# A change to a kernel

A Trainium2 kernel in raw Bass. Each change is traced through the code before it is run; then its result is given, and at the end why.

## The inputs

From the reference program:

~~~python
D_MODEL = 2048
BATCH = 1
SEQ = 256
DEPTH = 1
MIX_WIDTH = D_MODEL
DIFF_WIDTH = MIX_WIDTH // 2
MLA_WIDTH = MIX_WIDTH - DIFF_WIDTH
DH_DIFF = 64
DV_DIFF = 2 * DH_DIFF
H_DIFF = DIFF_WIDTH // DV_DIFF
QK_NOPE = 128
QK_ROPE = 64
QK_HEAD = QK_NOPE + QK_ROPE
V_MLA = 128
H_MLA = MLA_WIDTH // V_MLA
Q_LORA = 512
KV_LORA = 256
ROPE_THETA = 10000.0
D_FF = ((8 * D_MODEL + 3 * 256 - 1) // (3 * 256)) * 256
REL_BUCKETS = 32
REL_MAX_DIST = 128
Q_BLOCK = 128
EPS = 1e-6
Q_DIFF_COLS = H_DIFF * 2 * DH_DIFF
K_DIFF_COLS = H_DIFF * 2 * DH_DIFF
V_DIFF_COLS = H_DIFF * DV_DIFF
IN_COLS = Q_DIFF_COLS + K_DIFF_COLS + V_DIFF_COLS + Q_LORA + KV_LORA + QK_ROPE
MIX_WIDTH_2 = D_MODEL
GROUP_WIDTH = MIX_WIDTH_2 // 4
HEAD_DIM = 128
N_HEADS_PER_MIXER = GROUP_WIDTH // HEAD_DIM
CHUNK = 128
SHORT_CONV = 3
CONFORMER_CONV = 31
POOL_WINDOWS = (2, 4, 8, 16)
POOL_GROUP = GROUP_WIDTH // len(POOL_WINDOWS)
D_FF_2 = ((8 * D_MODEL // 3 + 255) // 256) * 256
PLE_DIM = 256
def setup_inputs(seed=0):
    out = dict(first_inputs(seed))
    for name, value in second_inputs(seed + 1).items():
        if name != "x":
            out[name + "_2"] = value
    return out
def setup_inputs(seed=0):
    import zlib
    import numpy as np
    out = dict(_drawn_inputs(seed))
    spreads = {}
    factors = {'g_norm1': 8.0,
     'g_q_diff': 8.0,
     'g_k_diff': 8.0,
     'lambda_vecs': 8.0,
     'g_subln': 24.021,
     'g_q_a': 8.0,
     'g_kv_a': 8.0,
     'g_q_mla': 8.0,
     'g_k_mla': 8.0,
     'g_norm2': 7.48,
     'sgu_ln_g_2': 49.6,
     'sgu_ln_b_2': 200.0,
     'sgu_b_2': 37.192,
     'cf_conv_b_2': 86.373,
     'cf_ln_g_2': 200.0,
     'cf_ln_b_2': 200.0,
     'norm_ple_g_2': 200.0,
     'norm_mix_g_2': 5.242,
     'pool_w_2': 3.689,
     'pool_scale_2': 8.0,
     'norm_ffn_g_2': 8.0,
     'p_2': 8.0,
     'w_ple_gate_2': 8.0,
     'w_ple_proj_2': 8.0}
    for name, (base, spread) in spreads.items():
        noise = np.random.default_rng([zlib.crc32(name.encode()), seed]).standard_normal(out[name].shape)
        drawn = base * np.exp(spread * noise) if base else spread * noise
        out[name] = __import__('jax').numpy.asarray(drawn.astype(out[name].dtype))
    for name, factor in factors.items():
        out[name] = (out[name] * factor).astype(out[name].dtype)
    return out
~~~

## The kernel

This version passes the check below. Parts that the changes do not touch are left out, as marked.

~~~python
import math
from contextlib import ExitStack
import concourse.bass as bass
import numpy as np
from concourse import mybir
F32 = mybir.dt.float32
F32R = mybir.dt.float32r
I32 = mybir.dt.int32
ALU = mybir.AluOpType
ACT = mybir.ActivationFunctionType
AX = mybir.AxisListType
P = 128
S = 256
TT = S // P
D = 2048
KT = D // P
NW = 512
PK = 2
UP = KT // PK
DFF = 5632
FFN_STEPS = DFF // NW
RAW, SPLIT = 6, 3
HEADS = 8
DH = 64
NOPE, ROPE, QK = 128, 64, 192
VW = 128
LAMBDA_INIT = 0.8 - 0.6 * math.exp(-0.3 * 0)
EPS = 1e-6
REL_BUCKETS, REL_MAX_DIST = 32, 128
ADA = 4
QUARTERS = 4
ADA_GROUPS = ((0, 2, 0), (0, 2, 1), (0, 2, 2), (0, 2, 3), (3, 5, 0), (3, 5, 1), (2, 3, None), (5, 6, None))
ADA_FIRST = (0, 8, 16, 24, 32, 48, 64, 80, 96)
ADA_PIECES = ADA_FIRST[-1]
ADA_BANK = 7
G_SHIFT2, G_GATE = 4, 6
def ada_group(n):
    return next(g for g in range(len(ADA_GROUPS)) if n < ADA_FIRST[g + 1])
AHEAD = SPLIT
# ... lines 40 to 44 left out
    half = REL_BUCKETS // 2
# ... lines 46 to 56 left out
def pool_matrices():
    s, t = np.arange(S)[:, None], np.arange(S)[None, :]
    out = []
    for w in POOL_WINDOWS:
        inside = ((s <= t) & (s > t - w)).astype(np.float64)
# ... lines 62 to 68 stand in the diff
    for name, size in sizes:
        first[name] = n
        n += size
    return first, n
FIRST, PIECES = stages()
LO_DVE = FIRST["ffn1"] + UP
LO_MIX, LO_POOL = FIRST["in2"] + 6, FIRST["ffn2"] + UP
# ... lines 76 to 89 left out
        quarter, rest = p // (2 * IN1_QUARTERED), p % (2 * IN1_QUARTERED)
# ... lines 91 to 94 left out
def in1_width(p):
    return LAT_TAIL if in1_piece(p)[0] == 1 else NW
# ... lines 97 to 100 left out
LATE, LATE_TILES = 1, 4
MIX_TILES = [4 * g + k for g in MIX_ORDER for k in range(4)]
OUT2_PIECES = [(u, j) for first, end in ((0, 4), (4, 6), (6, 8)) for u in (0, 1) for j in range(first, end)] + \
# ... lines 104 to 109 stand in the diff
    if b in AUX["cols"][:QUARTERS]:
        return 6
# ... lines 112 to 114 left out
def build(nc, io):
    with ExitStack() as ctx:
        def sem(name):
            return ctx.enter_context(nc.semaphore(name))
        base = 16512
        def at(name, kb, shape, dt=F32):
            return nc.alloc_sbuf_tensor_at(name, shape, dt, offset=base + int(kb * 1024))
# ... lines 122 to 131 left out
        ident = at("ident", 108, [P, P])
# ... lines 133 to 144 left out
        ssq = at("ssq", 111, [P, 64])
# ... lines 146 to 151 stand in the diff
        row_sum = at("row_sum", 111.875, [P, 2, 4])
        row_inv = at("row_inv", 111.9375, [P, 2, 4])
        rope_k = at("rope_k", 112, [P, TT, ROPE])
        rope_rows = at("rope_rows", 112.5, [P, 4 * ROPE])
        gq_rope, gk_rope = rope_rows[:, 0:ROPE], rope_rows[:, ROPE:2 * ROPE]
        cs = rope_rows[:, 2 * ROPE:4 * ROPE].rearrange("p (t d) -> p t d", t=TT)
        ada_raw = at("ada_raw", 114, [P, ADA, D])
# ... lines 159 to 168 stand in the diff
        kv_mla = at("kv_mla", 80, [P, TT, HEADS, NOPE + VW])
        q_pe = at("q_pe", 96, [P, TT, HEADS, ROPE])
        k_pe = at("k_pe", 170, [P, TT, HEADS, ROPE])
        probs = at("probs", 176.75, [P, 2, 2, TT, S])
        mixed_t = at("mixed_t", 184.75, [P, 2, 2, S])
        qk_t = at("qk_t", 189, [P, 2, 2, S])
        pe_t = at("pe_t", 193, [P, 2, 2, S])
        mixed = at("mixed", 197, [P, 2, TT, S])
        bias = at("bias", 201, [P, 2, TT, S])
        turn = at("turn", 205, [P, 4, TT, ROPE // 2 * 2])
        rope_t = at("rope_t", 174, [P, 2, HEADS * ROPE // 2])
        stage = at("stage", 189, [P, 4, PK * S])
        mod_rows = at("mod_rows", 189, [P, 4, NW])
# ... lines 182 to 213 left out
        ps = ctx.enter_context(nc.psum_tensor("ps", [P, 8, NW], F32))
# ... lines 215 to 220 stand in the diff
        aux_filled, aux_drained = sem("aux_filled"), sem("aux_drained")
        stage_hi, stage_lo = sem("stage_hi"), sem("stage_lo")
        small_landed, x_landed, consts_ready = sem("small_landed"), sem("x_landed"), sem("consts_ready")
        gate_landed = sem("gate_landed")
        step = sem("step")
# ... lines 226 to 231 stand in the diff
        maxes, exps_done, mix_ready = sem("maxes"), sem("exps_done"), sem("mix_ready")
        mix_turned, mix_copied, pv_done, pv_read = sem("mix_turned"), sem("mix_copied"), sem("pv_done"), sem("pv_read")
        bias_landed = [sem("bias_landed0"), sem("bias_landed1")]
        bias_used = sem("bias_used")
        tanh_done, hidden_ready, hidden_turned = sem("tanh_done"), sem("hidden_ready"), sem("hidden_turned")
        hid_hi_ready, hid_lo_ready = sem("hid_hi_ready"), sem("hid_lo_ready")
        out_landed = sem("out_landed")
# ... lines 239 to 282 left out
        def sp_ffn(sp, piece, name, g_view, u_view, d_view, between=None):
# ... lines 284 to 307 left out
        def _(sp):
            def piece(p, slot, view, j, u, width=NW):
                if not isinstance(p, int) or p >= RAW:
# ... lines 311 to 326 stand in the diff
            def bias_load(h):
                for t in range(TT):
                    src = bass.AP(io["rel_bias"].tensor, h * P * 2 * S + S - 1 - t * P, [[2 * S - 1, P], [1, S]])
# ... lines 330 to 342 stand in the diff
            for m in range(RAW, 4 * UP):
                weights(FIRST["out1"] + m)
            sp_ffn(sp, piece, "ffn1", io["w_gate"], io["w_up"], io["w_down"])
# ... lines 346 to 484 left out
        def _(act):
            def split(p, slot, hi_slot, rounds, width=NW):
                act.wait_ge(raw_landed[slot], rounds)
                if not isinstance(p, int) or p >= SPLIT:
                    act.wait_ge(pieces_used, p - SPLIT + 1)
                act.activation(w_hi[:, hi_slot, :, 0:width], raw[:, slot, :, 0:width], ACT.Copy).then_inc(hi_ready, 1)
            def splits(a, b, width=NW):
                for p in range(a, min(b, PIECES)):
                    split(p, p % RAW, p % SPLIT, 16 * (p // RAW + 1), width)
# ... lines 494 to 541 left out
            for q in range(4):
                for t, done in enumerate((y_scaled, y_ready)):
                    act.activation(y[:, t, q * NW:(q + 1) * NW], x[:, t, q * NW:(q + 1) * NW], ACT.Copy,
# ... lines 545 to 551 stand in the diff
            def h1_hi(quarter):
                for k in (2 * quarter, 2 * quarter + 1):
                    act.wait_ge(h1_ready, k + 1)
                    act.activation(fm_hi[:, 2 * k:2 * k + 2, :], fm_t[:, 2 * k:2 * k + 2, :], ACT.Copy).then_inc(stage_hi, 1)
# ... lines 556 to 558 left out
            for g in range(QUARTERS):
                copy_rows(g, mod_rows[:, g, :])
                h1_hi(g)
                part_splits(6 * g + AHEAD, 6 * g + 6 + AHEAD)
# ... lines 563 to 594 stand in the diff
                    act.wait_ge(logits_done, n - 1)
# ... lines 596 to 598 left out
                    gains = (col_b[:, 73:74], col_b[:, 74:75])
# ... lines 600 to 606 stand in the diff
                comps = 2 if n < HEADS else 1
                if n >= HEADS + 2:
                    act.wait_ge(mix_turned, n - 1)
                for c in range(comps):
                    for t in range(TT):
                        k = 2 * c + t
# ... lines 613 to 619 stand in the diff
            def copy_mix(n):
                act.wait_ge(mix_turned, n + 1)
                if n >= 2:
# ... lines 623 to 633 stand in the diff
                if s + 1 < 2 * HEADS:
# ... lines 635 to 644 stand in the diff
                    n = s - 3
# ... lines 646 to 676 left out
        def pool_ffn(rests, rest_loop, name, first):
            f = FIRST[name]
            rests(f + first, f + 16 + AHEAD)
            rest_loop(f + 16 + AHEAD, FFN_STEPS - 1, 24)
            p = f + 16 + 24 * (FFN_STEPS - 1)
# ... lines 682 to 687 stand in the diff
                                   ALU.subtract).then_inc(lo_ready, 1)
            def rests(a, b, width=NW):
# ... lines 690 to 696 left out
            def ada(n):
                if n >= ADA:
                    pool.wait_ge(ada_used, n - ADA + 1)
                pool.dma_start(ada_raw[:, n % ADA, :], io["w_ada"][n]).then_inc(ada_landed[n % ADA], 16)
            for n in range(ADA):
                ada(n)
            pool.memset(ident[:, :], 0.0).then_inc(pool_step, 1)
            pool.memset(ones[:, :], 1.0).then_inc(consts_ready, 1)
            pool.memset(unit_gain[:, :], 1.0).then_inc(consts_ready, 1)
# ... lines 706 to 713 stand in the diff
            dve, link, aux, rsqrt = env["dve"], env["link"], env["aux"], env["rsqrt"]
            mean_to_rstd, x_norm, operand_lo, copy_unit = env["mean_to_rstd"], env["x_norm"], env["operand_lo"], env["copy_unit"]
# ... lines 716 to 958 left out
        def _(dve):
            counts = {"step": 0, "aux": 0, "stage": OPERANDS["cq"], "low": LO_MIX}
            def link(ins):
                counts["step"] += 1
                ins.then_inc(step, 1)
                dve.wait_ge(step, counts["step"])
# ... lines 965 to 969 left out
            def rsqrt(dst, src, tmp):
                link(dve.tensor_scalar(dst.bitcast(I32), src.bitcast(I32), 1, None, ALU.arith_shift_right))
                link(dve.tensor_scalar(dst.bitcast(I32), dst.bitcast(I32), -1, 0x5F3759DF, ALU.mult, ALU.add))
                for _ in range(3):
# ... lines 974 to 982 stand in the diff
                mean_to_rstd(2, D)
                dve.sem_inc(rstd_ready, 1)
# ... lines 985 to 1006 left out
            def h2_lo(k):
# ... lines 1008 to 1010 left out
                if k >= 4:
                    dve.wait_ge(stage_lo, counts["stage"] - 4)
# ... lines 1013 to 1016 left out
                dve.sem_inc(aux_drained, 1)
# ... lines 1018 to 1024 stand in the diff
            def modulation(half, shift, shift_bias, gain, scale_bias, norm_gain):
                bank = aux().rearrange("p (b q r) -> p q b r", b=4, q=4)
                cols = slice(8 * half, 8 * half + 8)
# ... lines 1028 to 1079 left out
            for k in range(8):
                bank = aux()
                dve.tensor_copy(fm_t[:, 2 * k:2 * k + 2, :].rearrange("p k t -> p (k t)"), bank).then_inc(aux_drained, 1)
# ... lines 1083 to 1086 left out
            link(dve.tensor_scalar(gsub[:, 0:HEADS], col_b[:, 70:71].to_broadcast([P, HEADS]), 1.0 - LAMBDA_INIT, None, ALU.mult))
            for a in range(2):
# ... lines 1089 to 1102 stand in the diff
            def latents():
                for t in range(TT):
# ... lines 1105 to 1119 left out
            def in1_evacuate(r):
                if r == 0:
                    copy_unit(0, in1_end(0), lambda t: lat[:, t, 0:NW], bank=IN1_BANKS[0])
                elif r == 1:
                    copy_unit(1, in1_end(1), lambda t: lat[:, t, NW:832], LAT_TAIL, bank=IN1_BANKS[1])
                    dve.wait_ge(unit_read, 2)
                    latents()
                else:
                    copy_unit(r, in1_end(r), lambda t: qkv[:, t, (r - 2) * NW:(r - 1) * NW], bank=IN1_BANKS[r])
# ... lines 1129 to 1135 stand in the diff
                    h1_operand(p // 6)
                for r in range(8):
# ... lines 1138 to 1144 left out
                if p == 54:
                    qk_sums(1)
                    dve.sem_inc(qkv_read, 1)
# ... lines 1148 to 1150 left out
                    qk_scale(0)
# ... lines 1152 to 1166 stand in the diff
                                                  accum_out=ssq[:, 32 + t:33 + t]))
                for t in range(TT):
                    last = dve.tensor_scalar(ssq[:, 16 + 8 * t:24 + 8 * t], ssq[:, 16 + 8 * t:24 + 8 * t], ssq[:, 32 + t:33 + t], None, ALU.add)
# ... lines 1170 to 1207 stand in the diff
                    ins.then_inc(bias_used, 1)
                    dve.wait_ge(bias_used, n + 1)
                    dve.tensor_reduce(row_max[:, q, 0:4], probs[:, q, :, :, :].rearrange("p c t k -> p (c t) k"), AX.X, ALU.max,
                                      negate=True).then_inc(maxes, 1)
# ... lines 1212 to 1218 stand in the diff
                if n >= 2:
# ... lines 1220 to 1242 left out
            for s in range(2 * HEADS + 2):
                if 1 <= s <= 2 * HEADS:
# ... lines 1245 to 1264 stand in the diff
                    rsqrt(rstd[:, 0:16], ssq[:, 0:16], rtmp[:, 0:16])
                if s in (13, 14):
                    t = s - 13
                    v = y[:, t, 0:1024].rearrange("p (h d) -> p h d", d=VW)
                    dve.tensor_tensor(v, v, spread(8 * t, VW), ALU.mult).then_inc(sub_ready, 1)
# ... lines 1270 to 1449 left out
        def _(pe):
# ... lines 1451 to 1472 left out
            def product(hi, lo, kts, p, banks, width=NW, like=None, operand_after=None, mixers=False, part=None):
                like = p if like is None else like
                for kt in part or range(kts):
                    piece = like + kt // PK
                    tile = MIX_TILES[kt] if mixers else kt
                    if mixers and kt % 4 == 0:
                        pe.wait_ge(part_lo, kt // 4 + 1)
                    if kt % PK == 0:
                        if operand_after is not None:
                            pe.wait_ge(stage_lo, operand_after + kt // 2 + 1)
                        by_dve, count = low_count(piece)
                        pe.wait_ge(lo_dve if by_dve else lo_ready, p + (kt // PK + count - piece))
                    wh, wl = w_hi[:, piece % SPLIT, kt % PK, 0:width], w_lo[:, piece % RAW, kt % PK, 0:width]
                    for t in range(TT):
                        h, l = hi[:, tile, t * P:(t + 1) * P], lo[:, tile, t * P:(t + 1) * P]
                        for k, (a, b) in enumerate(((h, wh), (l, wh), (h, wl))):
                            last = pe.matmul(banks[t][:, 0:width], a, b, start=kt == 0 and k == 0, stop=kt == kts - 1 and k == 2)
                    if kt % PK == PK - 1:
                        last.then_inc(pieces_used, 1)
            def unit(r, hi, lo, kts, p, width=NW, operand_after=None, mixers=False, part=None):
                if r >= 2 and (part is None or part.start == 0):
                    pe.wait_ge(unit_read, r - 1)
                product(hi, lo, kts, p, (ps[:, 2 * (r % 2), :], ps[:, 2 * (r % 2) + 1, :]), width, None, operand_after, mixers, part)
            def ada(n):
                group = ada_group(n)
                m, last_m = n - ADA_FIRST[group], ADA_FIRST[group + 1] - ADA_FIRST[group] - 1
                if n == 0:
# ... lines 1500 to 1506 stand in the diff
                                     ada_raw[:, n % ADA, q * NW:(q + 1) * NW], start=m == 0, stop=m == last_m)
                last.then_inc(ada_used, 1)
            def turn_columns(group):
                pe.wait_ge(rows_ready, group + 1)
                bank = fill()
                for b in range(4):
                    last = pe.transpose(bank[:, b * P:(b + 1) * P], mod_rows[:, group % 4, b * P:(b + 1) * P], ident[:, :])
                last.then_inc(aux_filled, 1)
# ... lines 1515 to 1534 left out
            for quarter in range(QUARTERS):
                for k in range(6):
# ... lines 1537 to 1540 left out
                    if p == 4:
                        pe.wait_ge(aux_drained, 8)
                    in1(p)
                if quarter < QUARTERS - 1:
                    for n in range(8 * quarter + 13, 8 * quarter + 16):
# ... lines 1546 to 1560 stand in the diff
                    turn_tiles(2, lambda kt, t: lat[:, t, kt * P:(kt + 1) * P])
# ... lines 1562 to 1578 stand in the diff
                    pe.wait_ge(qk_ready, 1)
# ... lines 1580 to 1587 stand in the diff
                            src = qkv[:, t, a * 1024 + n * P:a * 1024 + (n + 1) * P]
# ... lines 1589 to 1591 left out
                if n >= HEADS and n % 2 == 0:
                    h = n - HEADS
# ... lines 1594 to 1613 stand in the diff
                        rows = slice(n % 2 * ROPE, (n % 2 + 1) * ROPE)
# ... lines 1615 to 1630 left out
            def head_values(n):
# ... lines 1632 to 1637 stand in the diff
                        last = pe.matmul(ps[:, 5, t * VW:(t + 1) * VW], mixed_t[:, n % 2, k, t * P:(t + 1) * P], v,
# ... lines 1639 to 1653 stand in the diff
            pe.wait_ge(pv_read, 2 * HEADS)
            pe.wait_ge(rows_ready, G_GATE + 2)
# ... lines 1656 to 1674 left out
    for first, end, part in ADA_GROUPS:
# ... lines 1676 to 1694 left out
        rows = np.concatenate([v.reshape(-1, P) for v in group], axis=0)
# ... lines 1696 to 1713 left out
    arrays, io, given = {}, {}, {}
# ... lines 1715 to 1722 left out
        io[name] = nc.dram_tensor(f"in_{name}", a.shape, F32, kind="ExternalInput").ap()
# ... lines 1724 to 1727 left out
~~~

## The check

Each version is built for the chip and then run in the instruction-level simulator with its race detector on. The run must end, and the outputs must be finite and agree with the reference within bounds. A version can fail by a data race, a semaphore race, a deadlock, NaN or inf, wrong values, a read of memory that it has not written, or a refusal by the build. The simulator fills memory that was never written with NaN and refuses most reads of bytes that still belong to an earlier tile.

## Change 1, to the kernel above

~~~diff
--- before.py
+++ after.py
@@ -62,7 +62,7 @@
         out.append(inside / np.minimum(t + 1, w) - (s == t))
     return np.stack(out, axis=1).astype(np.float32)
 def stages():
-    sizes = (("in1", 8 * UP), ("q_b", 3 * 2), ("kv_b", 4), ("out1", 4 * UP),
+    sizes = (("in1", 8 * UP), ("kv_b", 4), ("q_b", 3 * 2), ("out1", 4 * UP),
              ("ffn1", FFN_STEPS * (2 * UP + 4 * 2)), ("in2", 8 * UP), ("out2", 4 * UP),
              ("ffn2", FFN_STEPS * (2 * UP + 4 * 2)), ("ple_p", 4), ("ple_g", 4 * UP))
     first, n = {}, 0
@@ -104,6 +104,12 @@
     [(u, j) for u in (2, 3) for j in range(UP)]
 OUT2_ENDS = (14, 16, 24, 32)
 LEAD = 4
+STREAM = [(8 + u, "kv_b", u, 1) for u in range(4)] + [(12 + u, "q_b", u, 2) for u in range(3)]
+AFTER_LOGITS = {0: 0, 1: 2, 2: 4, 3: 5, 4: 6}
+AT_END = {0: 1, 1: 3}
+STREAM_STEPS = 5
+def stream_end(k):
+    return FIRST["kv_b"] + sum(pieces for _, _, _, pieces in STREAM[:k + 1])
 AUX = {"cols": (8, 9, 10, 11, 15, 16), "cq": 12, "ckv": 14, "mix1": 17, "gate": 25, "gate2": 29, "h2": 33, "in2": 41, "conf": 49, "pool": 52, "pool_w": 54, "su": 60, "ffn2": 66, "p": 74, "ple": 75}
 OPERANDS = {"h1": 0, "cq": 8, "ckv": 10, "mix1": 11, "h2": 19}
 def aux_bank(b):
@@ -146,6 +152,7 @@
         rstd = at("rstd", 111.25, [P, 64])
         rtmp = at("rtmp", 111.5, [P, 64])
         x_sq, x_rstd, x_half, x_gate = ssq[:, 56:64], rstd[:, 56:58], rstd[:, 58:60], rstd[:, 60:62]
+        q_scale = rstd[:, 40:56].rearrange("p (t h) -> p t h", t=TT)
         lam = at("lam", 111.75, [P, 4])
         col_half = at("col_half", 111.78125, [P, 8])
         row_max = at("row_max", 111.8125, [P, 2, 4])
@@ -159,10 +166,10 @@
         gate2 = at("gate2", 114, [P, D])
         qkv = at("qkv", 146, [P, TT, 3072])
         lat = at("lat", 170, [P, TT, 832])
-        cq_hi = at("cq_hi", 176.75, [P, 4, S], F32R)
-        cq_lo = at("cq_lo", 180.75, [P, 4, S], F32R)
-        ckv_hi = at("ckv_hi", 184.75, [P, 2, S], F32R)
-        ckv_lo = at("ckv_lo", 186.75, [P, 2, S], F32R)
+        cq_hi = at("cq_hi", 193, [P, 4, S], F32R)
+        cq_lo = at("cq_lo", 102, [P, 4, S], F32R)
+        ckv_hi = at("ckv_hi", 106, [P, 2, S], F32R)
+        ckv_lo = at("ckv_lo", 170, [P, 2, S], F32R)
         lam_rows = at("lam_rows", 153, [P, 4, DH])
         lam_junk = at("lam_junk", 154, [P, DH])
         q_mla = at("q_mla", 68, [P, TT, HEADS, QK])
@@ -215,6 +222,7 @@
         raw_landed = [sem(f"raw_landed{i}") for i in range(RAW)]
         hi_ready, lo_ready, pieces_used = sem("hi_ready"), sem("lo_ready"), sem("pieces_used")
         ada_landed = [sem(f"ada_landed{i}") for i in range(ADA)]
+        gate_piece_landed = [sem(f"gate_piece_landed{i}") for i in range(ADA)]
         ada_used, rows_ready, c_ready = sem("ada_used"), sem("rows_ready"), sem("c_ready")
         gated, h1_ready, lo_dve = sem("gated"), sem("h1_ready"), sem("lo_dve")
         unit_read, down_read = sem("unit_read"), sem("down_read")
@@ -226,6 +234,7 @@
         sumsq_act, rstd_ready, y_scaled = sem("sumsq_act"), sem("rstd_ready"), sem("y_scaled")
         c_landed, c_tanh_ready = sem("c_landed"), sem("c_tanh_ready")
         lam_ready, lam_exp = sem("lam_ready"), sem("lam_exp")
+        mla_rstd, mla_step = sem("mla_rstd"), sem("mla_step")
         qkv_read, squares = sem("qkv_read"), sem("squares")
         lat_ready, qk_ready, mla_ready = sem("lat_ready"), sem("qk_ready"), sem("mla_ready")
         heads_turned, heads_copied, logits_done = sem("heads_turned"), sem("heads_copied"), sem("logits_done")
@@ -311,16 +320,16 @@
                     sp.wait_ge(pieces_used, p - RAW + 1)
                 sp.dma_start(raw[:, slot, :, 0:width], weight_tile(view, u, j, width)).then_inc(raw_landed[slot], 16)
             def weights(p):
-                if p < FIRST["q_b"]:
+                if p < FIRST["kv_b"]:
                     r, j = in1_piece(p)
                     u, width = IN1_ORDER[r], in1_width(p)
                     piece(p, p % RAW, io["w_in"], j, u, width)
-                elif p < FIRST["kv_b"]:
+                elif p < FIRST["q_b"]:
+                    u = p - FIRST["kv_b"]
+                    piece(p, p % RAW, io["w_kv_b"], 0, u)
+                elif p < FIRST["out1"]:
                     u, j = (p - FIRST["q_b"]) // 2, (p - FIRST["q_b"]) % 2
                     piece(p, p % RAW, io["w_q_b"], j, u)
-                elif p < FIRST["out1"]:
-                    u = p - FIRST["kv_b"]
-                    piece(p, p % RAW, io["w_kv_b"], 0, u)
                 else:
                     u, j = (p - FIRST["out1"]) // UP, (p - FIRST["out1"]) % UP
                     piece(p, p % RAW, io["w_out"], j, u)
@@ -330,13 +339,23 @@
                     sp.dma_start(bias[:, h % 2, t, :], src).then_inc(bias_landed[h % 2], 16)
             sp.dma_start(x[:, :, :], io["x"].rearrange("b (t p) d -> p (b t) d", p=P)).then_inc(x_landed, 16)
             sp.wait_ge(ada_used, 3)
-            for p in range(FIRST["out1"] + RAW):
+            def ada(n):
+                sp.wait_ge(ada_used, n - ADA + 1)
+                sp.dma_start(ada_raw[:, n % ADA, :], io["w_ada"][n]).then_inc(gate_piece_landed[n % ADA], 16)
+            for p in range(FIRST["kv_b"] + RAW):
+                if p == FIRST["kv_b"]:
+                    bias_load(0)
+                    bias_load(1)
                 weights(p)
-            bias_load(0)
-            bias_load(1)
-            for h in range(2, HEADS):
-                sp.wait_ge(bias_used, h - 1)
-                bias_load(h)
+            for h in range(2 * HEADS):
+                ada(ADA_FIRST[G_GATE] + 2 * h)
+                ada(ADA_FIRST[G_GATE] + 2 * h + 1)
+                if h + 2 < HEADS:
+                    sp.wait_ge(bias_used, h + 1)
+                    bias_load(h + 2)
+                if h < STREAM_STEPS:
+                    weights(FIRST["kv_b"] + RAW + 2 * h)
+                    weights(FIRST["kv_b"] + RAW + 2 * h + 1)
             sp.wait_ge(ada_used, ADA_PIECES)
             sp.dma_start(gate[:, :], bass.AP(io["b_ada"].tensor, 2 * D, [[0, P], [1, D]])).then_inc(gate_landed, 16)
             sp.dma_start(gate2[:, :], bass.AP(io["b_ada"].tensor, 5 * D, [[0, P], [1, D]])).then_inc(gate_landed, 16)
@@ -545,7 +564,7 @@
                                    scale=rstd[:, t:t + 1]).then_inc(done, 1)
             def part_splits(a, b):
                 for p in range(a, b):
-                    split(p, p % RAW, p % SPLIT, 16 * (p // RAW + 1), in1_width(p) if p < FIRST["q_b"] else NW)
+                    split(p, p % RAW, p % SPLIT, 16 * (p // RAW + 1), in1_width(p) if p < FIRST["kv_b"] else NW)
             def copy_rows(group, dst):
                 act.wait_ge(ada_used, ADA_FIRST[group + 1])
                 act.activation(dst, ps[:, ADA_BANK, :], ACT.Copy).then_inc(rows_ready, 1)
@@ -563,32 +582,22 @@
             part_splits(24 + AHEAD, 32 + AHEAD)
             operand_hi(cq_hi, col_b[:, 64:68], 2, AUX["cq"])
             operand_hi(ckv_hi, col_b[:, 68:70], 1, AUX["ckv"])
-            part_splits(32 + AHEAD, 48 + AHEAD)
+            part_splits(32 + AHEAD, 43 + AHEAD)
             copy_rows(G_SHIFT2, mod_rows[:, 0, :])
+            part_splits(43 + AHEAD, 48 + AHEAD)
             act.wait_ge(unit_read, 6)
             for t in range(TT):
                 act.activation(y[:, t, :], qkv[:, t, 0:2048], ACT.Square).then_inc(squares, 1)
             part_splits(48 + AHEAD, 64 + AHEAD)
-            act.wait_ge(unit_read, 8)
-            following = 64 + AHEAD
-            for u in range(7):
-                r = 8 + u
-                end = FIRST["q_b"] + 2 * u + 2 if u < 3 else FIRST["kv_b"] + u - 2
-                splits(following, min(74, end + AHEAD))
-                following = min(74, end + AHEAD)
-                act.wait_ge(pieces_used, end)
-                dst, n = (q_mla, u) if u < 3 else (kv_mla, u - 3)
-                for t in range(TT):
-                    last = act.activation(dst[:, t, :, :].rearrange("p h d -> p (h d)")[:, n * NW:(n + 1) * NW],
-                                          ps[:, 2 * (r % 2) + t, :], ACT.Copy)
+            copy_rows(G_SHIFT2 + 1, mod_rows[:, 1, :])
+            def copy_latent(k):
+                r, name, u, _ = STREAM[k]
+                act.wait_ge(pieces_used, stream_end(k))
+                dst = (q_mla if name == "q_b" else kv_mla)
+                for t in range(TT):
+                    last = act.activation(dst[:, t, :, :].rearrange("p h d -> p (h d)")[:, u * NW:(u + 1) * NW],
+                                          ps[:, 2 + t, :], ACT.Copy)
                 last.then_inc(unit_read, 1)
-                if u == 2:
-                    copy_rows(G_SHIFT2 + 1, mod_rows[:, 1, :])
-                if u == 3:
-                    act.wait_ge(unit_read, 11)
-                    act.wait_ge(qkv_read, 1)
-                    for t in range(TT):
-                        act.activation(y[:, t, 0:1536], q_mla[:, t, :, :].rearrange("p h d -> p (h d)"), ACT.Square).then_inc(squares, 1)
             def copy_heads(n):
                 act.wait_ge(heads_turned, n + 1)
                 if n >= 2:
@@ -600,7 +609,7 @@
                 for a in range(2):
                     last = act.activation(qk_t[:, n % 2, a, :], ps[:, 4, a * S:(a + 1) * S], ACT.Copy, scale=gains[a])
                 if n >= HEADS and n % 2 == 0:
-                    last = act.activation(pe_t[:, n // 2 % 2, :, :].rearrange("p a t -> p (a t)"), ps[:, 1, :], ACT.Copy)
+                    last = act.activation(pe_t[:, n // 2 % 2, :, :].rearrange("p a t -> p (a t)"), ps[:, 3, :], ACT.Copy)
                 last.then_inc(heads_copied, 1)
             def exps(n):
                 act.wait_ge(maxes, n + 1)
@@ -613,7 +622,7 @@
                         if n < HEADS:
                             src, scale = probs[:, n % 2, c, t, :], 1.0
                         else:
-                            src, scale = ps[:, 2 * (n % 2), t * S:(t + 1) * S], QK ** -0.5
+                            src, scale = ps[:, 2 * (n % 2), t * S:(t + 1) * S], q_scale[:, t, n - HEADS:n - HEADS + 1]
                         last = act.activation(probs[:, n % 2, c, t, :], src, ACT.Exp, bias=row_max[:, n % 2, k:k + 1],
                                               scale=scale, accum_out=row_sum[:, n % 2, k:k + 1])
                 last.then_inc(exps_done, 1)
@@ -623,11 +632,6 @@
                     act.wait_ge(pv_done, n - 1)
                 act.activation(mixed_t[:, n % 2, :, :].rearrange("p k t -> p (k t)"), ps[:, 6, :], ACT.Copy).then_inc(mix_copied, 1)
             copy_heads(0)
-            act.wait_ge(unit_read, 15)
-            act.wait_ge(qkv_read, 2)
-            for t in range(TT):
-                act.activation(y[:, t, 0:1024].rearrange("p (h d) -> p h d", h=HEADS), kv_mla[:, t, :, 0:NOPE], ACT.Square)\
-                   .then_inc(squares, 1)
             for s in range(2 * HEADS + 1):
                 if s == HEADS:
                     copy_rows(G_GATE, gate_rows[:, :])
@@ -635,10 +639,28 @@
                     copy_heads(s + 1)
                 if s < 2 * HEADS:
                     exps(s)
+                if s in AFTER_LOGITS:
+                    copy_latent(AFTER_LOGITS[s])
                 if s >= 1:
                     copy_mix(s - 1)
-                if s == 2:
-                    splits(FIRST["out1"], FIRST["out1"] + AHEAD)
+                if s in AT_END:
+                    copy_latent(AT_END[s])
+                if s < STREAM_STEPS:
+                    splits(FIRST["kv_b"] + AHEAD + 2 * s, FIRST["kv_b"] + AHEAD + 2 * s + 2)
+                if s == 1:
+                    act.wait_ge(unit_read, 12)
+                    for t in range(TT):
+                        act.activation(y[:, t, 1024:2048].rearrange("p (h d) -> p h d", h=HEADS), kv_mla[:, t, :, 0:NOPE], ACT.Square)\
+                           .then_inc(squares, 1)
+                if s in (5, 6):
+                    t = s - 5
+                    act.wait_ge(unit_read, 15)
+                    act.wait_ge(squares, 4 + t)
+                    for h in range(HEADS):
+                        junk = slice(1024 + h // 2 * QK, 1024 + (h // 2 + 1) * QK)
+                        last = act.activation(y[:, h % 2, junk], q_mla[:, t, h, :], ACT.Square,
+                                              accum_out=ssq[:, 8 * t + h:8 * t + h + 1])
+                    last.then_inc(squares, 1)
                 if s == 2 * HEADS:
                     copy_rows(G_GATE + 1, gate2_rows[:, :])
                 if 3 <= s < HEADS + 3:
@@ -682,6 +704,44 @@
             rests(p + AHEAD, p + UP + AHEAD)
         @block.gpsimd
         def _(pool):
+            def mla_operands():
+                half, steps = ROPE // 2, [0]
+                def stepped(ins):
+                    steps[0] += 1
+                    ins.then_inc(mla_step, 1)
+                    pool.wait_ge(mla_step, steps[0])
+                def rope_gains(g):
+                    cos, sin = cs[:, :, 0:half], cs[:, :, half:ROPE]
+                    g1 = g[:, 0:half].unsqueeze(1).to_broadcast([P, TT, half])
+                    g2 = g[:, half:ROPE].unsqueeze(1).to_broadcast([P, TT, half])
+                    for k, (a, b) in enumerate(((cos, g1), (sin, g2), (cos, g2), (sin, g1))):
+                        last = pool.tensor_tensor(turn[:, k, :, 0:half], a, b, ALU.mult)
+                    stepped(last)
+                def spread(width, t):
+                    return rstd[:, 16 + 8 * t:24 + 8 * t].unsqueeze(2).to_broadcast([P, HEADS, width])
+                pool.wait_ge(mla_rstd, 1)
+                rope_gains(gk_rope)
+                rt = rope_t[:, :, 0:TT * half].rearrange("p a (t c) -> p a t c", t=TT)
+                k1, k2 = lat[:, :, 768:768 + half], lat[:, :, 768 + half:832]
+                for o, (a, b, op) in enumerate((((k1, 0), (k2, 1), ALU.subtract), ((k2, 2), (k1, 3), ALU.add))):
+                    pool.tensor_tensor(rt[:, 0], a[0], turn[:, a[1], :, 0:half], ALU.mult)
+                    stepped(pool.tensor_tensor(rt[:, 1], b[0], turn[:, b[1], :, 0:half], ALU.mult))
+                    stepped(pool.tensor_tensor(rope_k[:, :, o * half:(o + 1) * half], rt[:, 0], rt[:, 1], op))
+                for t in range(TT):
+                    pool.tensor_tensor(k_pe[:, t, :, :], rope_k[:, t, :].unsqueeze(1).to_broadcast([P, HEADS, ROPE]),
+                                       spread(ROPE, t), ALU.mult)
+                    pool.tensor_tensor(kv_mla[:, t, :, 0:NOPE], kv_mla[:, t, :, 0:NOPE], spread(NOPE, t), ALU.mult)
+                rope_gains(gq_rope)
+                pool.wait_ge(unit_read, 15)
+                rt = rope_t[:, :, :].rearrange("p a (h c) -> p a h c", h=HEADS)
+                for t in range(TT):
+                    x1, x2 = q_mla[:, t, :, NOPE:NOPE + half], q_mla[:, t, :, NOPE + half:QK]
+                    for o, (a, b, op) in enumerate((((x1, 0), (x2, 1), ALU.subtract), ((x2, 2), (x1, 3), ALU.add))):
+                        pool.tensor_tensor(rt[:, 0], a[0], turn[:, a[1], t, 0:half].unsqueeze(1).to_broadcast([P, HEADS, half]), ALU.mult)
+                        stepped(pool.tensor_tensor(rt[:, 1], b[0], turn[:, b[1], t, 0:half].unsqueeze(1).to_broadcast([P, HEADS, half]),
+                                                   ALU.mult))
+                        stepped(pool.tensor_tensor(q_pe[:, t, :, o * half:(o + 1) * half], rt[:, 0], rt[:, 1], op))
+                pool.sem_inc(mla_ready, 1)
             def rest(p, slot, hi_slot, width=NW):
                 pool.wait_ge(hi_ready, p + 1)
                 pool.tensor_tensor(w_lo[:, slot, :, 0:width], raw[:, slot, :, 0:width], w_hi[:, hi_slot, :, 0:width],
@@ -706,8 +766,9 @@
             pool.wait_ge(pool_step, 1)
             pool.affine_select(out=ident[:, :], in_=ident[:, :], compare_op=ALU.not_equal, fill=1.0, base=0,
                                pattern=[[-1, P]], channel_multiplier=1).then_inc(consts_ready, 1)
-            for n in range(ADA, ADA_PIECES):
+            for n in range(ADA, ADA_FIRST[G_GATE]):
                 ada(n)
+            mla_operands()
             pool_ffn(rests, rest_loop, "ffn1", LO_DVE - FIRST["ffn1"])
             pool_block2(pool, rests, rest_loop)
         def dve_block2(env):
@@ -974,9 +1035,10 @@
                     link(dve.tensor_tensor(tmp, dst, dst, ALU.mult))
                     link(dve.scalar_tensor_tensor(tmp, tmp, -0.5, src, ALU.mult, ALU.mult))
                     link(dve.scalar_tensor_tensor(dst, tmp, 1.5, dst, ALU.add, ALU.mult))
-            def mean_to_rstd(n, width):
-                link(dve.tensor_scalar(ssq[:, 0:n], ssq[:, 0:n], 1.0 / width, EPS, ALU.mult, ALU.add))
-                rsqrt(rstd[:, 0:n], ssq[:, 0:n], rtmp[:, 0:n])
+            def mean_to_rstd(n, width, start=0):
+                cols = slice(start, start + n)
+                link(dve.tensor_scalar(ssq[:, cols], ssq[:, cols], 1.0 / width, EPS, ALU.mult, ALU.add))
+                rsqrt(rstd[:, cols], ssq[:, cols], rtmp[:, cols])
             def norm_x():
                 dve.wait_ge(sumsq_act, 5)
                 link(dve.tensor_reduce(ssq[:, 0:2], x_sq.rearrange("p (t u) -> p t u", t=TT), AX.X, ALU.add))
@@ -1018,7 +1080,7 @@
                 dve.tensor_tensor(fm_lo[:, 2 * k:2 * k + 2, :].rearrange("p k t -> p (k t)"), stage[:, k % 4, :],
                                   fm_hi[:, 2 * k:2 * k + 2, :].rearrange("p k t -> p (k t)"), ALU.subtract).then_inc(stage_lo, 1)
             def rest(p):
-                slot, width = p % RAW, in1_width(p) if p < FIRST["q_b"] else NW
+                slot, width = p % RAW, in1_width(p) if p < FIRST["kv_b"] else NW
                 dve.wait_ge(hi_ready, p + 1)
                 dve.tensor_tensor(w_lo[:, slot, :, 0:width], raw[:, slot, :, 0:width], w_hi[:, p % SPLIT, :, 0:width],
                                   ALU.subtract).then_inc(lo_dve, 1)
@@ -1089,14 +1151,6 @@
                 link(dve.scalar_tensor_tensor(lam_junk[:, :], lam_rows[:, 2 * a, :], 1.0, lam_rows[:, 2 * a + 1, :],
                                               ALU.mult, ALU.mult, accum_out=lam[:, 2 + a:3 + a]))
                 dve.sem_inc(lam_ready, 1)
-            half = ROPE // 2
-            def rope_gains(g):
-                cos, sin = cs[:, :, 0:half], cs[:, :, half:ROPE]
-                g1 = g[:, 0:half].unsqueeze(1).to_broadcast([P, TT, half])
-                g2 = g[:, half:ROPE].unsqueeze(1).to_broadcast([P, TT, half])
-                for k, (a, b) in enumerate(((cos, g1), (sin, g2), (cos, g2), (sin, g1))):
-                    ins = dve.tensor_tensor(turn[:, k, :, 0:half], a, b, ALU.mult)
-                link(ins)
             dve.wait_ge(lam_exp, 1)
             link(dve.tensor_tensor(lam[:, 0:1], lam[:, 1:2], lam[:, 0:1], ALU.subtract))
             link(dve.tensor_scalar(lam[:, 0:1], lam[:, 0:1], -LAMBDA_INIT, None, ALU.add))
@@ -1129,7 +1183,7 @@
                     if r == 3:
                         operand_lo(cq_hi, cq_lo, col_b[:, 64:68], 2)
                         operand_lo(ckv_hi, ckv_lo, col_b[:, 68:70], 1)
-            for p in range(FIRST["out1"]):
+            for p in range(FIRST["kv_b"] + AHEAD):
                 rest(p)
                 if p < 4 * 6 and p % 6 == AHEAD - 1:
                     modulation1(p // 6)
@@ -1152,15 +1206,11 @@
                 if p == 60:
                     qk_scale(1).then_inc(qk_ready, 1)
             modulation(1, shift2, col_a[:, 80:96], gain2, col_a[:, 96:112], col_a[:, 64:80])
-            for t in range(TT):
-                dve.wait_ge(squares, 2 + t + 1)
-                last = dve.tensor_reduce(ssq[:, 8 * t:8 * t + 8], y[:, t, 0:1536].rearrange("p (h d) -> p h d", d=QK), AX.X, ALU.add)
-            link(last)
-            dve.sem_inc(qkv_read, 1)
             def latent_sums():
                 for t in range(TT):
-                    dve.wait_ge(squares, 4 + t + 1)
-                    last = dve.tensor_reduce(ssq[:, 16 + 8 * t:24 + 8 * t], y[:, t, 0:1024].rearrange("p (h d) -> p h d", d=NOPE), AX.X, ALU.add)
+                    dve.wait_ge(squares, 2 + t + 1)
+                    last = dve.tensor_reduce(ssq[:, 16 + 8 * t:24 + 8 * t],
+                                             y[:, t, 1024:2048].rearrange("p (h d) -> p h d", d=NOPE), AX.X, ALU.add)
                 link(last)
                 for t in range(TT):
                     link(dve.scalar_tensor_tensor(rtmp[:, :], lat[:, t, 768:832], 1.0, lat[:, t, 768:832], ALU.mult, ALU.mult,
@@ -1170,38 +1220,12 @@
                 link(last)
             def spread(col, width):
                 return rstd[:, col:col + HEADS].unsqueeze(2).to_broadcast([P, HEADS, width])
-            def scale_latent(t):
-                dve.tensor_tensor(q_mla[:, t, :, :], q_mla[:, t, :, :], spread(8 * t, QK), ALU.mult)
-                link(dve.tensor_tensor(kv_mla[:, t, :, 0:NOPE], kv_mla[:, t, :, 0:NOPE], spread(16 + 8 * t, NOPE), ALU.mult))
-            def rope_queries(t):
-                if t == 0:
-                    rope_gains(gq_rope)
-                rt = rope_t[:, :, :].rearrange("p a (h c) -> p a h c", h=HEADS)
-                x1, x2 = q_mla[:, t, :, NOPE:NOPE + half], q_mla[:, t, :, NOPE + half:QK]
-                for o, (a, b, op) in enumerate((((x1, 0), (x2, 1), ALU.subtract), ((x2, 2), (x1, 3), ALU.add))):
-                    dve.tensor_tensor(rt[:, 0], a[0], turn[:, a[1], t, 0:half].unsqueeze(1).to_broadcast([P, HEADS, half]), ALU.mult)
-                    link(dve.tensor_tensor(rt[:, 1], b[0], turn[:, b[1], t, 0:half].unsqueeze(1).to_broadcast([P, HEADS, half]),
-                                           ALU.mult))
-                    link(dve.tensor_tensor(q_pe[:, t, :, o * half:(o + 1) * half], rt[:, 0], rt[:, 1], op))
-                dve.sem_inc(mla_ready, 1)
-            def rope_keys():
-                rope_gains(gk_rope)
-                rt = rope_t[:, :, 0:TT * half].rearrange("p a (t c) -> p a t c", t=TT)
-                k1, k2 = lat[:, :, 768:768 + half], lat[:, :, 768 + half:832]
-                for o, (a, b, op) in enumerate((((k1, 0), (k2, 1), ALU.subtract), ((k2, 2), (k1, 3), ALU.add))):
-                    dve.tensor_tensor(rt[:, 0], a[0], turn[:, a[1], :, 0:half], ALU.mult)
-                    link(dve.tensor_tensor(rt[:, 1], b[0], turn[:, b[1], :, 0:half], ALU.mult))
-                    link(dve.tensor_tensor(rope_k[:, :, o * half:(o + 1) * half], rt[:, 0], rt[:, 1], op))
-                for t in range(TT):
-                    last = dve.tensor_tensor(k_pe[:, t, :, :], rope_k[:, t, :].unsqueeze(1).to_broadcast([P, HEADS, ROPE]),
-                                             spread(16 + 8 * t, ROPE), ALU.mult)
-                link(last)
             def logits(n):
                 q = n % 2
                 dve.wait_ge(logits_done, n + 1)
                 if n < HEADS:
                     dve.wait_ge(bias_landed[q], 32 * (n // 2 + 1))
-                    ins = dve.scalar_tensor_tensor(probs[:, q, :, :, :].rearrange("p c t k -> p c (t k)"), ps[:, 2 * q:2 * q + 2, :],
+                    ins = dve.scalar_tensor_tensor(probs[:, q, :, :, :].rearrange("p c t k -> p c (t k)"), ps[:, 0:2, :],
                                                    DH ** -0.5,
                                                    bias[:, q, :, :].rearrange("p t k -> p (t k)").unsqueeze(1).to_broadcast([P, 2, TT * S]),
                                                    ALU.mult, ALU.add)
@@ -1212,7 +1236,7 @@
                 else:
                     link(dve.tensor_reduce(row_max[:, q, 0:2], ps[:, 2 * q, :].rearrange("p (t k) -> p t k", t=TT), AX.X, ALU.max,
                                            negate=True))
-                    dve.tensor_scalar(row_max[:, q, 0:2], row_max[:, q, 0:2], QK ** -0.5, None, ALU.mult).then_inc(maxes, 1)
+                    dve.tensor_tensor(row_max[:, q, 0:2], row_max[:, q, 0:2], q_scale[:, :, n - HEADS], ALU.mult).then_inc(maxes, 1)
             def combine(n):
                 q = n % 2
                 dve.wait_ge(exps_done, n + 1)
@@ -1245,20 +1269,19 @@
                     combine(s - 1)
                 if s < 2 * HEADS:
                     logits(s)
+                if s < STREAM_STEPS:
+                    for p in range(FIRST["kv_b"] + AHEAD + 2 * s, FIRST["kv_b"] + AHEAD + 2 * s + 2):
+                        rest(p)
                 if s >= 2:
                     read_pv(s - 2)
-                if s == 3:
-                    for p in range(FIRST["out1"], FIRST["out1"] + AHEAD):
-                        rest(p)
-                if s == 1:
+                if s == 2:
                     latent_sums()
-                if s == 2:
-                    mean_to_rstd(32, QK)
-                    rope_keys()
-                if s in (3, 4):
-                    scale_latent(s - 3)
-                if s in (4, 5):
-                    rope_queries(s - 4)
+                    mean_to_rstd(16, QK, 16)
+                    dve.sem_inc(mla_rstd, 1)
+                if s == 7:
+                    dve.wait_ge(squares, 6)
+                    mean_to_rstd(16, QK)
+                    link(dve.tensor_scalar(q_scale[:, :, :].rearrange("p t h -> p (t h)"), rstd[:, 0:16], QK ** -0.5, None, ALU.mult))
                 if s == 12:
                     dve.wait_ge(sub_squared, HEADS)
                     link(dve.tensor_scalar(ssq[:, 0:16], ssq[:, 48:64], 1.0 / VW, EPS, ALU.mult, ALU.add))
@@ -1500,7 +1523,10 @@
                     pe.wait_ge(c_ready, 1)
                 if m == 0 and group:
                     pe.wait_ge(rows_ready, group)
-                pe.wait_ge(ada_landed[n % ADA], 16 * (n // ADA + 1))
+                if n < ADA_FIRST[G_GATE]:
+                    pe.wait_ge(ada_landed[n % ADA], 16 * (n // ADA + 1))
+                else:
+                    pe.wait_ge(gate_piece_landed[n % ADA], 16 * ((n - ADA_FIRST[G_GATE]) // ADA + 1))
                 for q in range(4):
                     kt = 2 * m + q // 2 if group < QUARTERS else m
                     last = pe.matmul(ps[32 * q:32 * q + 32, ADA_BANK, :], c_wide[:, kt, :],
@@ -1546,15 +1572,14 @@
                         ada(n)
                     turn_columns(quarter + 1)
             n = ADA_FIRST[G_SHIFT2]
-            for p in range(6 * QUARTERS, FIRST["q_b"]):
+            for p in range(6 * QUARTERS, FIRST["kv_b"]):
                 r, j = in1_piece(p)
                 if j == 0:
                     pe.wait_ge(unit_read, r - 1)
                 in1(p)
-                if p % 3 == 2:
+                while n < ADA_FIRST[G_SHIFT2] + 4 * (p + 1 - 6 * QUARTERS) // 5:
                     ada(n)
-                    ada(n + 1)
-                    n += 2
+                    n += 1
                 if p == in1_end(3) - 1:
                     pe.wait_ge(lat_ready, 1)
                     pe.wait_ge(unit_read, 3)
@@ -1562,17 +1587,12 @@
                     turn_tiles(1, lambda kt, t: lat[:, t, NW + kt * P:NW + (kt + 1) * P])
                 if p == 49:
                     turn_columns(G_SHIFT2)
-            while n < ADA_FIRST[G_SHIFT2 + 1] + 10:
-                ada(n)
-                n += 1
-            for u in range(3):
-                unit(8 + u, cq_hi, cq_lo, 4, FIRST["q_b"] + 2 * u, operand_after=OPERANDS["cq"] if u == 0 else None)
-                ada(58 + 2 * u)
-                ada(59 + 2 * u)
-            for u in range(4):
-                unit(11 + u, ckv_hi, ckv_lo, 2, FIRST["kv_b"] + u, operand_after=OPERANDS["ckv"] if u == 0 else None)
-                if u == 1:
-                    turn_columns(G_SHIFT2 + 1)
+            def latent_unit(k):
+                r, name, u, pieces = STREAM[k]
+                pe.wait_ge(unit_read, r)
+                hi, lo = (cq_hi, cq_lo) if name == "q_b" else (ckv_hi, ckv_lo)
+                product(hi, lo, PK * pieces, FIRST[name] + pieces * u, (ps[:, 2, :], ps[:, 3, :]),
+                        operand_after=OPERANDS["c" + name[:-2]] if u == 0 else None)
             def turn_heads(n):
                 if n == 0:
                     pe.wait_ge(aux_drained, counts["aux"])
@@ -1580,8 +1600,8 @@
                 else:
                     pe.wait_ge(heads_copied, n)
                 if n == HEADS:
-                    pe.wait_ge(mla_ready, TT)
-                    pe.wait_ge(maxes, HEADS - 1)
+                    pe.wait_ge(mla_ready, 1)
+                    pe.wait_ge(unit_read, 15)
                 for a in range(2):
                     for t in range(TT):
                         if n < HEADS:
@@ -1594,20 +1614,22 @@
                     for a in range(2):
                         for t in range(TT):
                             src = (q_pe, k_pe)[a][:, t, h:h + 2, :].rearrange("p h d -> p (h d)")
-                            last = pe.transpose(ps[:, 1, a * S + t * P:a * S + (t + 1) * P], src, ident[:, :])
+                            last = pe.transpose(ps[:, 3, a * S + t * P:a * S + (t + 1) * P], src, ident[:, :])
                 last.then_inc(heads_turned, 1)
             def head_logits(n):
                 q = n % 2
                 pe.wait_ge(heads_copied, n + 1)
-                if n >= 2:
+                if n == 0:
+                    pe.wait_ge(unit_read, 7)
+                elif n <= HEADS:
+                    pe.wait_ge(bias_used, n)
+                if n >= HEADS + 2:
                     pe.wait_ge(exps_done, n - 1)
-                elif n == 0:
-                    pe.wait_ge(unit_read, 15)
                 for t in range(TT):
                     if n < HEADS:
                         for c in range(2):
                             rows = slice(c * DH, (c + 1) * DH)
-                            last = pe.matmul(ps[:, 2 * q + c, t * S:(t + 1) * S], qk_t[rows, q, 0, t * P:(t + 1) * P],
+                            last = pe.matmul(ps[:, c, t * S:(t + 1) * S], qk_t[rows, q, 0, t * P:(t + 1) * P],
                                              qk_t[rows, q, 1, :], start=True, stop=True)
                     else:
                         out = ps[:, 2 * q, t * S:(t + 1) * S]
@@ -1632,6 +1654,8 @@
                 pe.wait_ge(mix_copied, n + 1)
                 if n >= 1:
                     pe.wait_ge(pv_read, n)
+                else:
+                    pe.wait_ge(aux_drained, counts["aux"])
                 for t in range(TT):
                     for k in range(2):
                         v = qkv[:, k, 2048 + n * VW:2048 + (n + 1) * VW] if n < HEADS else kv_mla[:, k, n - HEADS, NOPE:NOPE + VW]
@@ -1639,15 +1663,20 @@
                                          start=k == 0, stop=k == 1)
                 last.then_inc(pv_done, 1)
             turn_heads(0)
+            turn_columns(G_SHIFT2 + 1)
             for s in range(2 * HEADS + 2):
                 if s + 1 < 2 * HEADS:
                     turn_heads(s + 1)
                 if s < 2 * HEADS:
                     head_logits(s)
+                if s in AFTER_LOGITS:
+                    latent_unit(AFTER_LOGITS[s])
                 if s >= 2:
                     head_values(s - 2)
                 if 1 <= s <= 2 * HEADS:
                     turn_mix(s - 1)
+                if s in AT_END:
+                    latent_unit(AT_END[s])
                 if s < 2 * HEADS:
                     ada(ADA_FIRST[G_GATE] + 2 * s)
                     ada(ADA_FIRST[G_GATE] + 2 * s + 1)
~~~

### Trace

1. Hunks in order.
- `stages`: `kv_b` moves before `q_b`; kv_b is 64..67, q_b 68..73, out1 still starts at 74.
- `STREAM`, `AFTER_LOGITS`, `AT_END`, `stream_end`: the seven latent units move into the head loop.
- `q_scale` takes rstd columns 40..55; cq_hi goes to 193, cq_lo to 102, ckv_hi to 106, ckv_lo to 170.
- New semaphores `gate_piece_landed`, `mla_rstd`, `mla_step`.
- SP: piece order, bias loads before piece 64, gate ada pieces issued from SP.
- ACT: in1 splits, `copy_latent`, pe_t from bank 3, `exps` scale, squares.
- Pool: `mla_operands`; its ada loop stops at G_GATE.
- DVE: rests, `latent_sums`, `q_scale`, logits from banks 0:2.
- PE: ada waits, `latent_unit`, `turn_heads`, `head_logits`, `head_values`.

2. Piece counts. STREAM pieces are 1,1,1,1,2,2,2, so `stream_end` gives 65, 66, 67, 68, 70, 72, 74. Execution order over s: s=0 unit 0 then AT_END 1; s=1 unit 2 then 3; s=2 unit 4; s=3 unit 5; s=4 unit 6. That is ascending, so `pieces_used` counts match and r=8..14 ascend. ACT copies follow the same order. Does `unit_read` reach r in time? `latent_unit(0)` waits 8, each `copy_latent` adds one, and unit k waits 8+k. Final 15. Closed.

3. Splits and rests. ACT in1 splits end at 64+AHEAD=67; in the loop s adds 67+2s, 68+2s, to 76 after s=4. Old end was 74+3=77, exclusive; new exclusive end 67+10=77. DVE `range(64+3)` then 67+2s..68+2s, the same end. SP issues 64..69 first, then 70+2h, 71+2h for h<5, up to 79 = out1+RAW−1. Then `RAW` onward for out1. All agree. Does the split of 67, 68 at s=0 on ACT wait resolvably? `split(68)` needs pieces_used 66, met by unit 1 at the end of s=0 on PE. Unit 1 needs piece 65 low and unit_read 9. ACT at s=0: heads(1), exps(0), copy_latent(0), copy_latent(1), then the splits. PE s=0: turn_heads(1), logits(0), unit 0, unit 1, ada. Closed. At s=1 the splits 69, 70 need pieces_used 67, 68: units 2, 3 in s=1. At s=2, 71, 72 need 69, 70: unit 4. Unit 4 uses pieces 68, 69, split at s≤1. Unit 5 (70, 71) at s=3 uses splits of s=1 and s=2. Unit 6 (72, 73) at s=4 uses splits at s=2, s=3. Unit 2 and 3 use 66, 67 at s=1: 67 split at s=0. Consistent.

4. DVE rests in the same loop. s=0: logits(0), rests 67, 68. Rest 68 waits hi_ready 69, from ACT at the end of s=0. exps(0) needs only maxes(0). DVE s=1 does combine(0), then logits(1). PE s=1 order: turn_heads(2), logits(1) waiting `bias_used` 1, units 2, 3 with turn_mix(0) between. turn_mix(0) needs mix_ready from combine(0), DVE at s=1 start. Unit 3 follows and needs rest 67 from DVE s=0. Rest 70 at DVE s=1 needs ACT's split 70, needing pieces_used 68 from unit 3 after turn_mix(0). combine(0) precedes in DVE s=1. ACT s=1: copy_heads(2), exps(1), copy_latent(2), copy_mix(0), copy_latent(3), splits 69, 70, squares. No cycle.
SP raw slots: piece p waits pieces_used p−5. For h=0, 70 waits 65; 71 waits 66. h=1: 73 waits 68. Before them SP waits on ada(64+2h), ada_used 64+2h−3, and `bias_used` h+1.

5. SP gate ada. Does SP block a piece needed earlier? h=0: n=80+0? ADA_FIRST = (0,8,16,24,32,48,64,80,96) and G_GATE=6, so ADA_FIRST[6]=64. ada(64) waits ada_used 61, ada(65) waits 62. Those come from PE's in1 loop: p+1−24 reaches 40, 4*40//5=32, so n runs 32→64. Good. h=0 needs bias_used 1, from DVE logits(0); pieces 70, 71 are needed at splits s=1 (70). h=1: ada(66), ada(67) wait 63, 64. h=2: ada(68), ada_used 65 and 66, PE end of s=0. Pieces 74, 75 then for ACT s=3. Piece 72 at h=1, after bias_used 2 (DVE s=1 logits), is needed at ACT s=2. h=3: ada 70, 71 need 67, 68, PE s=1. Fine. The last: h=15 reaches 95. Wait values `16*((n-64)//4+1)` start from 16 at n=64: matches a fresh semaphore. ada_raw slot n%4 is freed by ada_used n−3. Pool's own `ada_raw` writes 60..63 differ by slot; order to SP's write is through ada_used. Closed.

6. PE ada group 5: `m==0 and group` waits rows_ready group. For group 5 (48..63), rows_ready 5 comes from `copy_rows(4)`, needing ada_used 48. ada(47) is issued when 4*(p−23)//5 ≥16, p=43: 4*20/5=16. So ada(48) comes at p=45 (4*22//5=17). ACT copies row group 4 after splits to exclusive 46, that is through p=45, with 45's split waiting pieces_used 43. PE at p=45 needs pieces through 45: split. Then ada(48) waits rows_ready 5, and copy_rows waits ada_used 48, done at p=43. No cycle. turn_columns(4) at p=49 waits rows_ready 5. Group 5 ends ada_used 64 at p=63; copy_rows(5) follows splits to 66; split 66 needs pieces_used 64, i.e. in1(63). Good. Group 6 ada(64) waits rows_ready 6. `turn_columns(5)` uses mod_rows[1], at 191..193; stage is 189..197, cq_hi starts at 193.

7. SBUF overlaps. cq_hi 193..197 overlaps pe_t (193..197) and stage slots 2, 3. stage has 4 slots of PK*S*4 = 2 KiB: slots 2, 3 are 193..197. 
   - `mod_rows` slots 2, 3 also lie there, but groups 4 and 5 use slots 0 and 1, and groups 2, 3 are transposed in the first quarters.
   - `stage`'s printed reader is `h2_lo`, later; whether `operand_lo` uses it is in left-out lines.
   - `copy_heads(8)` first writes `pe_t`, after `heads_turned` 9, and `turn_heads(8)` waits `unit_read` 15, so every cq product is over.
   - ckv_lo 170..172 lies on lat[0, 0:512], the cq columns. The ckv bank is filled after the cq turns, and TensorE matmuls complete in program order. lat[0, 768:832] sits at 173..173.25, clear.
   - `k_pe` (170..174) is written by Pool after `mla_rstd`, which follows squares 4, hence `unit_read` 12, hence all kv products. rope_k has read lat by then.
   - cq_lo 102..106 and ckv_hi 106..108 follow q_pe (96..100) and stop at ident (108). Any earlier owner of 100..108, or of bias 201..205, is in left-out lines.
   - qk_t[1] (191..193) shares `mod_rows[:, 1]`: copy_heads(1) waits heads_turned 2, issued on PE after `turn_columns(G_SHIFT2 + 1)`.

8. PSUM. Can logits(0) in banks 0, 1 meet the copy of unit 7? The former `unit(8)` wrote banks 0, 1 after only unit_read 7, so unit 7 is not there; 7 suffices. Units take banks 2, 3 after unit_read 8. For n=1..8, `bias_used` n says the DVE has read logits n−1. n=8 uses bank 0; n=9 uses bank 2, freed by unit_read 15; n=10 waits exps_done 9, the reader of bank 0. Bank 3 for pe_t is free for the same reason and is next written after heads_copied.
   The Trainium skill warns that a write and a read by two engines in one bank and quadrant is an error, so `turn_columns` for group 5 matters: it is fill 16, now after turn_heads(0) filled bank 4. The return for 16 in `aux_bank` is left out. The added `pe.wait_ge(aux_drained, counts["aux"])` before the first write of bank 5 fits bank 5; nothing printed places it in bank 4. No fault can be read off.

9. Removed PE wait `exps_done` for n<8: does anything lose its guard? DVE runs combine(s−1), waiting exps_done, before logits(s), so row_max and probs keep theirs. qk_t is guarded by `logits_done` n−1 in copy_heads.

10. Pool `mla_operands`. It first waits `mla_rstd`. rstd 16:32, lat and kv squares precede it on the DVE. In each pair, the first product is followed by `stepped` on the second; the skill gives GPSIMD FIFO order per Q7 core, and every operand is partition-local, so the cross-core warning does not bite. `turn` is rewritten only after stepped readers. No operand is in PSUM. The final `sem_inc` follows a stepped write. turn_heads(8) waits mla_ready 1.

11. Arithmetic. q_mla stays unscaled; rope is linear, so q_scale[:, t, h] = rstd·QK^-0.5 multiplies row t's logits in `exps` and the negated maximum alike. k keeps its rstd on nope and rope parts. ssq 16:32 and 0:16 are separate columns. Squares count: 2, then 4, then 5 and 6; DVE waits 3, 4, then 6 at s=7. The ACT junk ends at 1792, inside y's upper half, whose DVE reads at s=2 precede maxes 6. q_scale 40..55 misses x_rstd at 56. Values agree.

12. Could s=7 hang? PE's turn_heads(8) waits for Pool, which needs unit_read 15 from ACT s=4 and mla_rstd from DVE s=2; neither needs PE s=7. ACT squares at s=6 need nothing later. `qkv_read` loses its second increment and both printed waits together. No cycle.

13. The riskiest new access is fill 16 between head transposes, closed as far as printed by the new wait before bank 5; next is cq_lo at 102, where any earlier owner is unprinted. No printed line yields a fault, so the forecast is a pass.

Verdict before the run: it passes the check (chance of passing: 73 in 100).

### Result

The version passed the check. It also gave the right result on a Trainium2 chip.

## Why change 1 passed

A near version failed with a data race:

~~~text
RaceCondition: Single-core race (core 0)
READ(ckv_hi_87) without proper synchronization with prior op WRITE(mixed_t_96) which is Activation instruction #128, but this READ is only synchronized with Activation instructions through #127.
Prior Instruction I-1461 : ACT Activation wait:S[mix_turned]>=1 out=[dt.float32@mixed_t_96_set:[[1024, 128], [1, 512]]] in=[dt.float32@ps_set+3072:[[4096, 128], [1, 512]], 0, 1, 0] func=ActivationFunctionType.Copy  update:S[mix_copied]++1
[cut]
~~~

From that version to this one:

~~~diff
--- before.py
+++ after.py
@@ -167,8 +167,8 @@
         qkv = at("qkv", 146, [P, TT, 3072])
         lat = at("lat", 170, [P, TT, 832])
-        cq_hi = at("cq_hi", 176.75, [P, 4, S], F32R)
-        cq_lo = at("cq_lo", 180.75, [P, 4, S], F32R)
-        ckv_hi = at("ckv_hi", 184.75, [P, 2, S], F32R)
-        ckv_lo = at("ckv_lo", 186.75, [P, 2, S], F32R)
+        cq_hi = at("cq_hi", 193, [P, 4, S], F32R)
+        cq_lo = at("cq_lo", 102, [P, 4, S], F32R)
+        ckv_hi = at("ckv_hi", 106, [P, 2, S], F32R)
+        ckv_lo = at("ckv_lo", 170, [P, 2, S], F32R)
         lam_rows = at("lam_rows", 153, [P, 4, DH])
         lam_junk = at("lam_junk", 154, [P, DH])
@@ -656,6 +656,8 @@
                     t = s - 5
                     act.wait_ge(unit_read, 15)
+                    act.wait_ge(squares, 4 + t)
                     for h in range(HEADS):
-                        last = act.activation(y[:, t, 1024:1024 + QK], q_mla[:, t, h, :], ACT.Square,
+                        junk = slice(1024 + h // 2 * QK, 1024 + (h // 2 + 1) * QK)
+                        last = act.activation(y[:, h % 2, junk], q_mla[:, t, h, :], ACT.Square,
                                               accum_out=ssq[:, 8 * t + h:8 * t + h + 1])
                     last.then_inc(squares, 1)
~~~

Moving the latent products into the head loop is where this could most easily break, because it keeps their operands alive while the heads write their own buffers. The earlier addresses were safe in the passing kernel: `head_logits(0)` waited `unit_read` 15, so every latent product had been read out before the heads wrote `probs` and `mixed_t`.

In the near version `ckv_hi` sat at 184.75 KiB and took 2 KiB, exactly `mixed_t` slot 0 (184.75 to 186.75). PE now issues `turn_mix(0)` at s=1 and then, by `AT_END`, unit 3, which reads `ckv_hi`. ACT's `copy_mix(0)` waits `mix_turned` 1 and writes that slot. Nothing orders the two, and a write that comes before the read destroys the operand. The message names that pair: the write is I-1461 with `wait:S[mix_turned]>=1`; the reader is likely unit 3.

`cq_hi` and `cq_lo` shared `probs` (176.75 to 184.75) in the same way, written by `logits(0)` and `logits(1)` before units 4 to 6 read them (not run apart).

The lines that hold it put them at 193, 102, 106 and 170. Of the printed later owners, `pe_t` waits behind `unit_read` 15 in `turn_heads(8)`, and `k_pe` behind `mla_rstd`.

The rule, from code and message: where the old reader and the new writer are instructions of two engines, a shared address needs the old reader finished before the new writer.

The trace in hindsight. Step 7 decided it, by checking the later owners of the new addresses; it did not say that the old ones collided with `mixed_t` and `probs`. Two false details: step 5, "Pieces 74, 75 then for ACT s=3": at s=3 ACT splits 73 and 74, and 75 comes at s=4. Step 9, "Removed PE wait `exps_done` for n<8": the wait goes for n=2 to 9; step 8 covers 8 and 9. Neither changes the outcome. Steps 7 and 8 left open the earlier owners of 100 to 108 KiB and of `bias`, whether `operand_lo` uses `stage`, and the bank of fill 16; the pass shows no fault there in the simulator. Step 13 ranked fill 16 first and `cq_lo` at 102 next; it did not name the overlap of `ckv_hi` with `mixed_t` that had failed in the near version.

To carry over. When work is moved later into a loop, list every buffer it still reads, with start and end in KiB, and check each against whatever the loop writes at the same addresses before the last such read.
